# A change to a kernel

A Trainium2 kernel in raw Bass. Each change is traced through the code before it is run; then its result is given, and at the end why.

## The inputs

From the reference program:

~~~python
D_MODEL = 1024
BATCH = 1
SEQ = 512
DEPTH = 2
N_A_LAYERS = DEPTH // 2
N_B_LAYERS = DEPTH - N_A_LAYERS
EPS = 1e-6
CHUNK = 128
A_WIDTH = 2 * D_MODEL
A_GROUP_WIDTH = 256
A_GROUPS = A_WIDTH // A_GROUP_WIDTH
HEAD_DIM = 128
DILATED_GROUPS = ((128, 1), (512, 4), (2048, 16))
N_GROUPS = len(DILATED_GROUPS)
Q_HEADS_PER_GROUP = D_MODEL // HEAD_DIM
KV_HEADS_PER_GROUP = 2
Q_PER_KV = Q_HEADS_PER_GROUP // KV_HEADS_PER_GROUP
N_Q_HEADS = N_GROUPS * Q_HEADS_PER_GROUP
N_KV_HEADS = N_GROUPS * KV_HEADS_PER_GROUP
B_WIDTH = Q_HEADS_PER_GROUP * HEAD_DIM
BAND = 128
DEPTH_2 = 1
HEAD_DIM_2 = 64
FOX_HEADS = 8
DIFF_HEADS = 4
FOX_WIDTH = FOX_HEADS * HEAD_DIM_2
DIFF_WIDTH = DIFF_HEADS * 2 * HEAD_DIM_2
MIX_WIDTH = FOX_WIDTH + DIFF_WIDTH
IN_WIDTH = 3 * FOX_WIDTH + FOX_HEADS + 3 * DIFF_WIDTH
D_FF = ((8 * D_MODEL // 3 + 255) // 256) * 256
BLOCK_Q = 128
_drawn_inputs = setup_inputs
def setup_inputs(seed=0):
    out = dict(first_inputs(seed))
    for name, value in second_inputs(seed + 1).items():
        if name != "x":
            out[name + "_2"] = value
    return out
def setup_inputs(seed=0):
    import zlib
    import numpy as np
    out = dict(_drawn_inputs(seed))
    spreads = {}
    factors = {'a_ada_b': 8.0,
     'a_norm_g': 4.894,
     'a_sgu_g': 8.0,
     'a_b_spatial': 8.0,
     'kv_ada_b': 8.0,
     'kv_norm_g': 8.0,
     'k_norm_g': 8.0,
     'b_ada_b': 8.0,
     'b_norm_g': 8.0,
     'b_q_norm_g': 8.0,
     'ln1_g_2': 42.424,
     'ln2_g_2': 42.761,
     'b_f_2': 192.487,
     'fox_qk_g_2': 59.235,
     'diff_qk_g_2': 64.0,
     'diff_lam_2': 3.196,
     'diff_norm_g_2': 200.0}
    for name, (base, spread) in spreads.items():
        noise = np.random.default_rng([zlib.crc32(name.encode()), seed]).standard_normal(out[name].shape)
        drawn = base * np.exp(spread * noise) if base else spread * noise
        out[name] = __import__('jax').numpy.asarray(drawn.astype(out[name].dtype))
    for name, factor in factors.items():
        out[name] = (out[name] * factor).astype(out[name].dtype)
    return out
~~~

## The kernel

This version passes the check below. Parts that the changes do not touch are left out, as marked.

~~~python
import math
import numpy as np
import concourse.bass as bass
from concourse import mybir
from concourse.alu_op_type import AluOpType as ALU
F32 = mybir.dt.float32
F32R = mybir.dt.float32r
ACT = mybir.ActivationFunctionType
AX = mybir.AxisListType.X
P = 128
TOK = 512
TB = TOK // P
# ... lines 13 to 38 left out
ROWS = [("whole", w) for w in range(W_GU1 + FF_GROUPS[0][2])]
for group, (first, count, whole) in enumerate(FF_GROUPS):
# ... lines 41 to 113 left out
def program(nc, d):
    base = 16512
    top = [base]
    def at(name, shape, off, dt=F32):
        return nc.alloc_sbuf_tensor_at(name, shape, dt, offset=off)
# ... lines 119 to 226 left out
    qk = [[at(f"qk{s}_{n}", [P, TOK], big + (4 * s + n) * 2 * KB) for n in range(4)] for s in range(2)]
# ... lines 228 to 230 left out
    c_rows = [at(f"c_rows{kind}", [P, 4, TOK], big + (24 + 16 * kind) * KB) for kind in range(2)]
    c_row = [c_rows[n % 2][:, n // 2, :] for n in range(8)]
    c_masked = [at(f"c_masked{n}", [P, TOK], big + (32 + 16 * (n % 2) + 2 * (n // 2)) * KB) for n in range(8)]
    cum_dram = nc.dram_tensor("cum_rows", (8, TOK), F32, kind="Internal").ap()
    sq_hi_2, sq_lo_2 = at("sq_hi_2", [P, TOK], T[2], F32R), at("sq_lo_2", [P, TOK], up + 70 * KB, F32R)
    s_2 = [at(f"s_2{s}", [P, 2, TOK], off) for s, off in enumerate((up + 56 * KB, up + 60 * KB, off_blocks))]
# ... lines 237 to 270 left out
    G = [nc.alloc_psum_tensor(f"acc{n}", [P, TOK], F32) for n in range(4)]
# ... lines 272 to 317 left out
    qk2_done, s2_freed, max2_part, exp2_done = sem("qk2_done"), sem("s2_freed"), sem("max2_part"), sem("exp2_done")
    inv2_done, p2_ready, turn2_done, pt2_done, pv2_done = sem("inv2_done"), sem("p2_ready"), sem("turn2_done"), sem("pt2_done"), sem("pv2_done")
# ... lines 320 to 334 left out
    UNITS2 = [(kind, qb) for qb in range(TB) for kind in (2, 0, 1)]
# ... lines 336 to 364 left out
    TURNS = [[(0, P), (1, 0), (1, P), (2, 0)], [(2, P), (3, 0), (3, P)]]
    TURNS += [[(c, lo) for c in pair for lo in (2 * P, 3 * P)] for pair in ((0, 1), (2, 3))]
    def s_reads(u):
        before = sum(2 if kind == 2 else 1 for kind, qb in UNITS2[:u])
        return before, before % 2
    block = nc.Block()
    with block:
        @block.sync
        def _(sp):
# ... lines 374 to 418 left out
            def first_load(half):
                for par in range(2):
                    part = slice(1024 * half, 1024 * half + 1024)
# ... lines 422 to 476 left out
            def tail_load(n):
                used = FF_GROUPS[2][1] * 256 if n >= ROW_OF["whole", W_DOWN[2]] else 2048
                src = weights[bass.ds(n, 1), :, 0:used].rearrange("a p n -> p (a n)")
                kind, before = ROWS[n - 2]
                if kind == "whole":
# ... lines 482 to 492 left out
        def _(pool):
# ... lines 494 to 510 left out
            for e in range(2):
                if e:
                    pool.wait_ge(half_ready, 1)
                part = slice(64 * e, 64 * e + 64)
# ... lines 515 to 537 left out
        def _(act):
# ... lines 539 to 591 left out
            def v_chunk(u, par, first=False):
                n = 2 * u + par - W_V
                for hb in range(2):
                    act.wait_ge(mm_done, 4 * u + 2 * par + hb + 1)
                    if first:
# ... lines 597 to 682 left out
            def head(n, p, mho, attend, project):
# ... lines 684 to 694 left out
                def exps(c):
                    act.wait_ge(max_done, 4 * m + c + 1)
                    lo = P if c == 0 else 0
                    nc.scalar.activation(s_b[c][:, lo:256], s_b[c][:, lo:256], ACT.Exp, bias=row_stat[:, 0, 0, c:c + 1],
# ... lines 699 to 704 left out
                def turn_copy(m, c):
                    act.wait_ge(turn_done, 4 * m + c + 1)
                    ge(act, pv_done, 4 * m + c - 1)
                    width = P * len(TURNS[c])
                    nc.scalar.activation(p_t[c % 2][:, 0:width], (T0, T1)[c % 2][:, 0:width], ACT.Copy).then_inc(pt_act, 1)
# ... lines 710 to 747 left out
            head(0, 0, None, False, True)
            head(1, 1, None, True, True)
            head(2, 0, 0, True, True)
            with act.Fori(2, QH // 2) as i:
                head(2 * i - 1, 1, i - 2, True, True)
                head(2 * i, 0, i - 1, True, True)
            head(QH - 1, 1, QH // 2 - 2, True, True)
            head(QH, 0, QH // 2 - 1, True, False)
# ... lines 756 to 794 left out
            def turn2_copy(n):
                act.wait_ge(turn2_done, n + 1)
                width = (UNITS2[n % 12][1] + 1) * P
                nc.scalar.activation(pt_2[n % 3][:, 0:width], T0[:, 0:width], ACT.Copy).then_inc(pt2_done, 1)
# ... lines 799 to 809 left out
            def spread_load():
                act.wait_ge(cum_stored, 16)
                for kind in range(2):
                    rows = cum_dram.rearrange("(a k) t -> k a t", k=2)[kind]
                    act.dma_start(c_rows[kind][:, :, :], rows.partition_broadcast(P)).then_inc(c_row_loaded, 16)
# ... lines 815 to 823 left out
            for t in range(1, 5):
# ... lines 825 to 827 left out
                for u in range(12):
# ... lines 829 to 835 left out
                    kind, qb = UNITS2[u]
                    width = (qb + 1) * P
                    sets = 2 if kind == 2 else 1
                    act.wait_ge(s2_freed, 16 * a + s_reads(u)[0] + sets)
                    for e in range(sets):
                        ex = nc.scalar.activation(s_2[n % 3][:, e, 0:width], s_2[n % 3][:, e, 0:width], ACT.Exp, scale=-1.0,
# ... lines 842 to 959 left out
            for group, (first, count, whole) in enumerate(FF_GROUPS):
# ... lines 961 to 992 left out
        def _(dve):
# ... lines 994 to 997 left out
            def to_lo(u, par, used=2048):
                dve.wait_ge(hi_done, 2 * u + par - 1)
                ge(dve, lo_done, 2 * u + par - 2)
                hi, lo = weights_at(u, par)
                nc.vector.tensor_tensor(lo[:, 0:used], w_raw[par][:, 0:used], f32(hi[:, 0:used]), ALU.subtract).then_inc(lo_done, 1)
            def to_lo_half(u, par, half):
                dve.wait_ge(hi_done, 2 * u + par - 1)
                dve.wait_ge(lo_done, 2 * u + par - 2)
                part = slice(1024 * half, 1024 * half + 1024)
# ... lines 1007 to 1022 left out
            def add_bias(lo, hi):
                dve.wait_ge(ada_done, hi - FIRST_MODS)
                nc.vector.tensor_tensor(mods[:, lo:hi], mods[:, lo:hi], mod_bias[:, lo:hi], ALU.add).then_inc(mods_ready, 1)
# ... lines 1026 to 1036 left out
            def square_rest(n, hi, full, lo):
                dve.wait_ge(qsq_ready, n)
                nc.vector.tensor_tensor(lo[:, :], full[:, :], f32(hi[:, :]), ALU.subtract).then_inc(qlo_ready, 1)
# ... lines 1040 to 1054 left out
            def x_norm(k, e, first):
# ... lines 1056 to 1061 left out
                dve.wait_ge(hx_start, first + 1)
# ... lines 1063 to 1065 left out
            def h_rest(e, kt, shift, dilate, h=(h_hi, h_lo)):
                dve.wait_ge(hhi_done, 8 * e + kt + 1)
                src, hi, lo = hx[kt % 2][:, :], f32(h[0][:, kt, :]), h[1][:, kt, :]
                if dilate:
                    src, hi, lo = dilated(src), four(hi), four(lo)
                stt(lo, src, mods[:, shift + kt:shift + kt + 1], hi, ALU.add, ALU.subtract).then_inc(hlo_done, 1)
# ... lines 1072 to 1080 left out
            def x_rest(i, m, dilate=False):
                dve.wait_ge(xghi_done, 8 * i + m + 1)
                if dilate:
                    src, hi, lo = dilated(x[:, m, :]), four(f32(h_hi[:, m, :])), four(h_lo[:, m, :])
                else:
                    src, hi, lo = x[:, m, :], f32(xg_hi[:, m, :]), xg_lo[m][:, :]
                stt(lo, src, gscale[:, m:m + 1], hi, ALU.mult, ALU.subtract).then_inc(xglo_done, 1)
# ... lines 1088 to 1097 left out
            def rescale(n, acc, mm, dilate=False):
                dve.wait_ge(mm_done, mm)
# ... lines 1100 to 1103 left out
            def update_x(m, acc, gate, mm, n, dilate=False):
                dve.wait_ge(mm_done, mm)
                xm = dilated(x[:, m, :]) if dilate else x[:, m, :]
                stt(xm, four(acc) if dilate else acc, mods[:, bass.ds(m + gate, 1)], xm, ALU.mult, ALU.add).then_inc(acc_freed, n)
            def up_unit(kt):
# ... lines 1109 to 1113 left out
                pair = slice(2 * kt, 2 * kt + 2)
# ... lines 1115 to 1272 left out
            def head(n, p, mh, mho, attend, project):
# ... lines 1274 to 1276 left out
                first = attend and isinstance(n, int) and n == 1
                later = 0 if first else 1
# ... lines 1279 to 1283 left out
                def z_divide(part, parts):
                    dve.wait_ge(z_part, 2 * n - 1 + later)
                    s = slice(TOK // parts * part, TOK // parts * (part + 1))
# ... lines 1287 to 1291 left out
                def logits(c):
# ... lines 1293 to 1298 left out
                    lo = P if c == 0 else 0
                    stt(s_b[c][:, lo:256], bias_blocks[:, lo:256], slope(0), bank[:, lo:256], ALU.mult, ALU.add)
                    for g in (1, 2):
                        s = slice(P * (g + 1), P * (g + 2))
# ... lines 1303 to 1336 left out
                def weigh(side, c):
                    lo, hi = (P if c == 0 else 0, 256) if side == 0 else (256, TOK)
                    return nc.vector.tensor_scalar(s_b[c][:, lo:hi], s_b[c][:, lo:hi], row_weight[:, 4 * side + c:4 * side + c + 1], None, ALU.mult)
# ... lines 1340 to 1353 left out
                if attend:
# ... lines 1355 to 1359 left out
                    if project:
                        z_divide(0, 2 if first else 1)
                if project:
                    q_rest(0)
                if first:
# ... lines 1365 to 1367 left out
                if project:
                    if not first:
# ... lines 1370 to 1377 left out
                if attend:
# ... lines 1379 to 1382 left out
                    if first:
                        z_divide(1, 2)
                    if project:
                        z_gate(2 if first else 1)
# ... lines 1387 to 1410 left out
                    z_gate(2)
                    dve.wait_ge(acc_freed, 2 * W_OUTB - 16)
            head(0, 0, None, None, False, True)
            head(1, 1, 0, None, True, True)
            head(2, 0, 0, 0, True, True)
            with dve.Fori(2, QH // 2) as i:
                head(2 * i - 1, 1, i - 1, i - 2, True, True)
                head(2 * i, 0, i - 1, i - 1, True, True)
            head(QH - 1, 1, QH // 2 - 1, QH // 2 - 2, True, True)
            head(QH, 0, QH // 2 - 1, QH // 2 - 1, True, False)
            head_output(QH + 1, 1)
            head_rest(QH + 1, 1, QH // 2 - 1)
            gain(3, SCALE_1, G_LN1, 2)
            shift_split(1, SHIFT_1)
            nc.vector.memset(gate_one[:, :], 1.0).then_inc(fgate_dve, 1)
            for c in range(4):
                w = W_OUTB + c
                if c == 3:
                    dve.wait_ge(wfhi_done, 1)
                    nc.vector.tensor_tensor(wf_lo[:, :, 0:8], wf_raw[:, :, :], f32(wf_hi[:, :, 0:8]), ALU.subtract).then_inc(wflo_done, 1)
                for half in range(2):
                    update_x(2 * c + half, G[2 * (w % 2) + half][:, :], GATE_B, 2 * w + half + 1, 1, True)
                    if 0 < 2 * c + half < KT - 1:
                        x_rest(1, 2 * c + half - 1)
                if c < 3:
                    to_lo(*divmod(w + 2, 2))
            x_rest(1, KT - 2)
            u, par = divmod(W_Q2 + 1, 2)
            hi, lo = weights_at(u, par)
            dve.wait_ge(gate_hi_half, 1)
            ge(dve, lo_done, 2 * u + par - 2)
            nc.vector.tensor_tensor(lo[:, 0:1024], w_raw[par][:, 0:1024], f32(hi[:, 0:1024]), ALU.subtract)
            dve.wait_ge(hi_done, 2 * u + par - 1)
            nc.vector.tensor_tensor(lo[:, 1024:2048], w_raw[par][:, 1024:2048], f32(hi[:, 1024:2048]), ALU.subtract).then_inc(lo_done, 1)
            x_rest(1, KT - 1)
            x_norm(N_X2, 3, 1)
            h_split(3, SHIFT_1, False)
            shift_sum(1, 1)
            rescale(2, G[0][:, :], 2 * W_Q2 + 1)
            square_rest(31, sq_hi_2, sq[0], sq_lo_2)
            dve.wait_ge(fgate_act, 1)
            nc.vector.tensor_scalar(gate_min[:, :], T0[0:8, :], bf_col[:, :], 0.0, ALU.add, ALU.min).then_inc(fgate_dve, 1)
            dve.wait_ge(bias_ready, 2)
            dve.wait_ge(acc_freed, 2 * W_Q2 - 15)
            shifted(qk[0][0][:, :], pre[2][:, :], w_shift[:, 0:1], gains[:, 1:2], 3)
            to_lo(*divmod(W_Q2 + 2, 2))
            scale_first(norm2(0, 0), qk[0][0][:, :], qk[0][0][:, :], 1.0)
            newton(norm2(0, 0), 64)
            square_rest(32, sq_hi_2, sq[0], sq_lo_2)
            scale_last(norm2(0, 0), qk[0][0][:, :])
            dve.wait_ge(fgate_act, 3)
            dve.wait_ge(fgate_dve, 2)
            nc.vector.tensor_tensor(gate_log[:, :], gate_ln[:, :], gate_min[:, :], ALU.subtract).then_inc(fgate_dve, 1)
            dve.wait_ge(fgate_dve, 3)
            nc.vector.tensor_tensor_scan(cum[:, :], gate_one[:, :], gate_log[:, :], 0.0, ALU.mult, ALU.add).then_inc(fgate_dve, 1)
            def fox_rest(a):
                dve.wait_ge(mhi_done, 2 * a + 1)
                nc.vector.tensor_tensor(m_lo[:, a, :], AD[:, :], f32(m_hi[:, a, :]), ALU.subtract).then_inc(mlo_done, 1)
            def diff_first(a):
                scale_first(norm_d(a), d_out[:, :], T1[:, :], gains[:, 5:6]).then_inc(diff_freed, 1)
            def diff_last(a):
                newton(norm_d(a), P)
                scale_last(norm_d(a), d_out[:, :])
            def rest2(k):
                square_rest(k - N_2 + 31, sq_hi_2, sq[0], sq_lo_2)
            def diff_rest(a):
                dve.wait_ge(mhi_done, 2 * a + 2)
                nc.vector.tensor_tensor(m_lo[:, 4 + a, :], d_out[:, :], f32(m_hi[:, 4 + a, :]), ALU.subtract).then_inc(mlo_done, 1)
            def least(out, score, bias, start, value):
                return nc.vector.tensor_tensor_reduce(out, score, bias, -1.0, start, ALU.add, ALU.min, value)
            def mask_rows(a):
                mask = consts[:, K_MASK:K_MASK + P].unsqueeze(1).broadcast_to([P, TB, P])
                for kind in range(2):
                    nc.vector.tensor_tensor(c_masked[2 * a + kind][:, :].rearrange("p (b k) -> p b k", b=TB),
                                            c_row[2 * a + kind].rearrange("p (b k) -> p b k", b=TB), mask, ALU.add)\
                        .then_inc(c_masked_done, 1)
            def logits2(n):
                a, u = divmod(n, 12)
                kind, qb = UNITS2[u]
                width = (qb + 1) * P
                before, first = s_reads(u)
                sets = 2 if kind == 2 else 1
                dve.wait_ge(qk2_done, n + 1)
                if kind == 1 and n > 2:
                    dve.wait_ge(turn2_done, n - 2)
                if kind == 2:
                    dve.wait_ge(dist_scaled, a)
                    for e in range(2):
# ... lines 1499 to 1505 stand in the diff
                        start = stat2[:, 0, n % 2, 1:2]
                        least(s[:, below], score[:, below], c_row[head][:, below], FAR, start).then_inc(max2_part, 1)
                    dve.wait_ge(c_masked_done, head + 1)
                    if qb > 0:
                        dve.wait_ge(max2_part, 6 * a + sum(1 for k, b in UNITS2[:u + 1] if k < 2 and b > 0))
                    least(s[:, own], score[:, own], c_masked[head][:, own], start, stat2[:, 0, n % 2, 0:1]).then_inc(s2_freed, 1)
            def weights2(n):
                a, u = divmod(n, 12)
                kind, qb = UNITS2[u]
                width = (qb + 1) * P
                sets = 2 if kind == 2 else 1
                dve.wait_ge(exp2_done, n + 1)
                i0 = 20 * a + u + sum(2 for e in UNITS2[:u] if e[0] == 2)
                nc.vector.reciprocal(stat2[:, 2, n % 2, 0:sets], stat2[:, 1, n % 2, 0:sets]).then_inc(inv2_done, 1)
                dve.wait_ge(inv2_done, i0 + 1)
                p1 = s_2[n % 3][:, 0, 0:width]
                if kind < 2:
                    nc.vector.tensor_scalar(p1, p1, stat2[:, 2, n % 2, 0:1], None, ALU.mult).then_inc(p2_ready, 1)
                else:
                    nc.vector.tensor_scalar(p1, p1, stat2[:, 2, n % 2, 0:1], None, ALU.mult).then_inc(inv2_done, 1)
                    nc.vector.tensor_tensor(lam_inv[:, 0:1], stat2[:, 2, n % 2, 1:2], neg_lam[:, :], ALU.mult).then_inc(inv2_done, 1)
                    dve.wait_ge(inv2_done, i0 + 3)
                    stt(p1, s_2[n % 3][:, 1, 0:width], lam_inv[:, 0:1], p1, ALU.mult, ALU.add).then_inc(p2_ready, 1)
            def head_normed(mi, bank):
                scale_first(norm2(0, mi), qk[0][mi][:, :], bank[:, :], gains[:, 1 + mi:2 + mi]).then_inc(acc_freed, 1)
                if mi == 2:
                    rest2(norm2(0, 3))
                newton(norm2(0, mi), 64)
                scale_last(norm2(0, mi), qk[0][mi][:, :])
            def v2_copy(t, half):
                dve.wait_ge(mm_done, 2 * (W_Q2 + 3 * t) + half + 5)
                nc.vector.tensor_copy(v_2[t % 2][:, 2 * half:2 * half + 2, :], G[half][:, :].rearrange("p (t n) -> p t n", t=2))\
                    .then_inc(acc_freed, 1)
            head_normed(1, G[1])
            rest2(norm2(0, 2))
            to_lo(*divmod(W_Q2 + 3, 2))
            head_normed(2, G[2])
            head_normed(3, G[3])
            for half in range(2):
                v2_copy(0, half)
            dve.wait_ge(c_row_loaded, 32)
            mask_rows(0)
            for t in range(1, 5):
                w0 = W_Q2 + 3 * t
                a = t - 1
                project = t < 4
                for u in range(13):
                    n = 12 * a + u
                    if not project and u == 1:
                        rest2(norm_d(a - 1))
                    if u < 12:
                        logits2(n)
                        if project and u in (4, 6, 8):
                            rest2(norm2(t, u // 2 - 1))
                        if n >= 1:
                            weights2(n - 1)
                    if project and a >= 1 and u == 0:
                        rest2(norm_d(a - 1))
                    if project and u == 2:
                        rest2(norm2(t, 0))
                    if project and u == 10:
                        dve.wait_ge(s2_freed, 16 * a + s_reads(10)[0])
                        nc.vector.tensor_scalar(consts[:, K_DIST:K_DIST + TOK], consts[:, K_DIST:K_DIST + TOK], SLOPES_D[t] / SLOPES_D[a], None,
                                                ALU.mult).then_inc(dist_scaled, 1)
                        mask_rows(t)
                    if project and u in (2, 12):
                        to_lo(*divmod(w0 + (1 if u == 2 else 3), 2))
                    if a >= 1 and u == (1 if project else 2):
                        diff_first(a - 1)
                    if a >= 1 and u == (1 if project else 5):
                        diff_last(a - 1)
                    if a >= 1 and project and u == 4:
                        fox_rest(a - 1)
                    if a >= 1 and u == (4 if project else 8):
                        diff_rest(a - 1)
                    if project and u in (3, 5, 7, 9):
                        mi = u // 2 - 1
                        kn, tile = norm2(t, mi), qk[t % 2][mi][:, :]
                        scale_first(kn, tile, G[mi % 2][:, :], gains[:, 1 + mi:2 + mi]).then_inc(acc_freed, 1)
                        newton(kn, 64)
# ... lines 1586 to 1710 left out
            for group, (first, count, whole) in enumerate(FF_GROUPS):
# ... lines 1712 to 1759 left out
        def _(pe):
            def mm(out, lhsT, rhs, start, stop):
                return nc.tensor.matmul(out, lhsT, rhs, start=start, stop=stop)
            def split(out, parts, n, pieces):
                for kt in pieces:
                    a_hi, a_lo, b_hi, b_lo = parts(kt)
                    mm(out, a_hi, b_hi, kt == 0, False)
                    mm(out, a_hi, b_lo, False, False)
                    last = mm(out, a_lo, b_hi, False, kt == n - 1)
                return last
            def columns(out, par, half, kts, hi, lo_kt, pieces=None):
# ... lines 1771 to 1773 left out
                for kt in pieces or range(kts):
                    a_hi, a_lo = wh[:, kt, P * half:P * half + P], wl[:, kt, P * half:P * half + P]
                    mm(out, a_hi, hi[:, kt, :], kt == 0, False)
                    mm(out, a_hi, lo_kt(kt), False, False)
                    last = mm(out, a_lo, hi[:, kt, :], False, kt == kts - 1)
# ... lines 1779 to 1781 left out
            def rows(out, par, t, lo, n, pieces=range(KT), h=(h_hi, h_lo), w=(wv_hi, wv_lo)):
                wh = w[0][par][:, :].rearrange("p (k n) -> p k n", k=KT)
                wl = w[1][par][:, :].rearrange("p (k n) -> p k n", k=KT)
                s = slice(P * t, P * t + P)
                return split(out, lambda kt: (h[0][:, kt, s], h[1][:, kt, s], wh[:, kt, lo:lo + n], wl[:, kt, lo:lo + n]), KT, pieces)
# ... lines 1787 to 1790 left out
            def add_squares(k, norm, sq=sq):
                pe.wait_ge(sq_added, 6 * k + 6)
                pe.wait_ge(newton_done, norm)
                mm(NB[:, :], ones, sq_sum[:, :], True, False)
                pe.wait_ge(sq_ready, 8 * k + 8)
                mm(NB[:, :], ones, sq[1][:, :], False, True).then_inc(sum_done, 1)
            def xg_lo_of(m):
                return xg_lo[m][:, :]
            def shift_bias(i, par, halves, kts):
# ... lines 1800 to 1802 left out
                for kt in kts:
                    for half in range(halves):
                        s, out = slice(P * half, P * half + P), AD[:, 2 * half:2 * half + 2]
                        mm(out, wh[:, kt, s], sh_pair[:, kt, :], (kt, half) == (0, 0), False)
                        last = mm(out, wl[:, kt, s], sh_pair[:, kt, :], False, (kt, half) == (KT - 1, halves - 1))
# ... lines 1808 to 1823 left out
            def stay_busy(n):
                for _ in range(n):
                    mm(AD[:, :], idle[:, 0:P], idle[:, :], True, True)
            pe.wait_ge(one_ready, 1)
            pe.wait_ge(c_loaded, 16)
            for n in range(2):
                mm(G[n][:, :], one_row[:, :], c_in[:, TOK * n:TOK * n + TOK], True, True).then_inc(c_spread_in, 1)
# ... lines 1831 to 1833 left out
            for i in range(KT // 2):
                pe.wait_ge(sq_added, (1, 2, 4, 6)[i])
                last = mm(NB[:, :], ones, sq_first[2 * i][:, :], i == 0, i == KT // 2 - 1)
            last.then_inc(sum_done, 1)
            stay_busy(16)
            def v_pair(u, first=False):
                for par in range(2):
                    chunk_ready(u, par)
                    for hb in range(2):
                        ge(pe, v_gelu_done, 4 * u + 2 * par + hb - 3)
                        for t in range(2):
                            if first and (par, hb, t) == (0, 0, 0):
                                last = rows_late(G[0][:, 0:256], 0, 0, 256)
                                mm(G[0][:, 256:352], ones_r[:, :], ones_r[:, 0:96], True, True)
# ... lines 1848 to 1851 left out
            for kt in range(KT):
# ... lines 1853 to 1855 left out
                for par in range(2):
                    for t in range(TB):
                        last = mm(FIRST_V[par][t][:, 0:256], h_full[:, kt, P * t:P * t + P], w_first[par][:, kt, :], kt == 0, kt == KT - 1)
                        if kt == KT - 1 and t % 2 == 1:
                            last.then_inc(mm_done, 1)
            def rows_late(out, par, t, n):
                wh = wv_hi[par][:, :].rearrange("p (k n) -> p k n", k=KT)
                wl = wv_lo[par][:, :].rearrange("p (k n) -> p k n", k=KT)
                s = slice(P * t, P * t + P)
                for kt in range(KT):
                    mm(out, h_hi[:, kt, s], wh[:, kt, 0:n], kt == 0, False)
                    mm(out, h_hi[:, kt, s], wl[:, kt, 0:n], False, False)
                for kt in range(KT):
                    h_ready(0, kt)
                    last = mm(out, h_lo[:, kt, s], wh[:, kt, 0:n], False, kt == KT - 1)
# ... lines 1871 to 1874 left out
            def uz_pair(u):
                jj = 2 * u - W_UZ
                for par in range(2):
# ... lines 1878 to 1887 left out
                    for c in range(TB):
                        mixed_c = mm((T0, T1)[par][:, P * c:P * c + P], v_stage[par][:, c, :], ws_t[:, u - W_UZ // 2, :], True, True)
# ... lines 1890 to 1894 left out
            def out_a(u, first=False):
                for par in range(2):
# ... lines 1897 to 1899 left out
                    for piece in (range(KT), range(KT, AT - 2), range(AT - 2, AT)):
                        if first and par == 0:
# ... lines 1902 to 1909 left out
            def sum_squares(k, n, lhs, hi, lo):
                pe.wait_ge(qlo_ready, n)
                pe.wait_ge(newton_done, k)
                mm(NB[:, :], lhs[:, :], hi[:, :], True, False)
                mm(NB[:, :], lhs[:, :], lo[:, :], False, True).then_inc(sum_done, 1)
# ... lines 1915 to 1958 left out
            def head(n, p, attend, project, prior):
# ... lines 1960 to 1963 left out
                def piece(mi):
# ... lines 1965 to 1972 left out
                    first = isinstance(n, int) and n == 0
# ... lines 1974 to 1979 left out
                    for i, kts in enumerate(parts):
                        if first and mi == 0:
# ... lines 1982 to 1995 left out
                def scores(c):
# ... lines 1997 to 2001 left out
                    s = slice(P * c, P * c + P)
                    for b in (c - 1, c):
                        if b >= 0:
                            lo = P * (b - c + 1)
                            mm(bank[:, lo:lo + P], q_n[q][0][:, s], natural(k_t[:, q, :], b), True, True)
                    mm(bank[:, 256:384], q_n[q][1][:, s], k_t[:, 2 + q, s], True, True)
                    mm(bank[:, 384:512], q_n[q][2][:, s], k_t[:, 4 + q, s], True, True).then_inc(qk_done, 1)
                def spread_stats():
                    pe.wait_ge(apart_done, m + 1)
                    mm(T1[:, 0:64], spread, row_apart[:, :, :].rearrange("p c n -> p (c n)"), True, True).then_inc(spread_done, 1)
                def turn(c):
# ... lines 2013 to 2015 left out
                    for b, (tile, lo) in enumerate(TURNS[c]):
                        turned = nc.tensor.transpose((T0, T1)[c % 2][:, P * b:P * b + P], s_b[tile][:, lo:lo + P], ident)
# ... lines 2018 to 2040 left out
                    turn(1)
                if project:
                    piece(3)
                else:
                    early_output(1, (2, 6), 6)
                if attend:
                    if prior:
                        pe.wait_ge(head_out, m)
                    values(m, q, 0)
                    values(m, q, 1)
                    turn(2)
                    turn(3)
                if not project:
                    early_output(1, (3,), 7)
                    early_output(0, (3,), 7)
            def values(m, q, c):
                if isinstance(m, int) and (m, c) == (0, 0):
                    pe.wait_ge(v_placed, 16 * 16)
                pe.wait_ge(pt_act, 4 * m + c + 1)
                for n, (tile, lo) in enumerate(TURNS[c]):
                    weights = p_t[c % 2][:, P * n:P * n + P]
                    if c < 2:
                        last = mm(natural(AD[:, :], tile), v_b[:, tile - 1 + lo // P, P * q:P * q + P], weights, (c, n) == (0, 0), False)
                    else:
                        g = lo // P - 1
                        last = mm(AD[:, P * tile:P * tile + P], v_b[:, tile, P * (2 * g + q):P * (2 * g + q + 1)], weights, False, (c, n) == (3, 3))
                last.then_inc(pv_done, 1)
            def yb_lo_of(kt):
                return yb_lo[:, kt, :]
            def early_output(half, kts, heads):
                chunk_ready(*divmod(W_OUTB, 2))
                if half == 0:
                    pe.wait_ge(acc_freed, 2 * W_OUTB - 17)
                else:
                    pe.wait_ge(z_freed, QH)
                pe.wait_ge(yblo_done, heads)
                columns(G[half][:, :], W_OUTB % 2, half, KT, yb_hi, yb_lo_of, kts)
            head(0, 0, False, True, False)
            head(1, 1, True, True, False)
            head(2, 0, True, True, True)
            with pe.Fori(2, QH // 2) as i:
                head(2 * i - 1, 1, True, True, True)
                head(2 * i, 0, True, True, True)
            head(QH - 1, 1, True, True, True)
            head(QH, 0, True, False, True)
            values(QH - 1, 1, 2)
            values(QH - 1, 1, 3)
            def output(w0, hi, lo_kt, lo_made, rest, early, between=None):
                late = tuple(kt for kt in range(KT) if kt not in early)
                for c, kts in ((1, early), *((0, (kt,)) for kt in rest), (1, late), (2, range(KT)), (3, range(KT))):
                    w = w0 + c
                    if between and c == 1 and kts is early:
                        pe.wait_ge(lo_half_done, 1)
                    else:
                        chunk_ready(*divmod(w, 2))
                    if c == 0:
                        pe.wait_ge(lo_made, KT - len(rest) + rest.index(kts[0]) + 1)
                    for half in range(2):
                        if c >= 2:
                            pe.wait_ge(acc_freed, 2 * w + half - 19)
                        if between and c == 1 and kts is early and half == 0:
                            columns(G[2 * (w % 2) + half][:, :], w % 2, half, KT, hi, lo_kt, kts[:2])
                            between()
                            chunk_ready(*divmod(w, 2))
                            last = columns(G[2 * (w % 2) + half][:, :], w % 2, half, KT, hi, lo_kt, kts[2:])
                        else:
                            last = columns(G[2 * (w % 2) + half][:, :], w % 2, half, KT, hi, lo_kt, kts)
                        if kts is not early and KT - 1 in kts:
                            last.then_inc(mm_done, 1)
            pe.wait_ge(s_freed, 4 * QH)
            output(W_OUTB, yb_hi, yb_lo_of, yblo_done, (7,), (0, 4))
            raw_chunk(1, W_Q2, 1, xg_hi, xg_lo_of, 2 * W_Q2 - 17, 2, N_X2)
            def head_squares(k, lhs):
                sum_squares(k, k - N_2 + 31, lhs, sq_hi_2, sq_lo_2)
            pe.wait_ge(wflo_done, 1)
            pe.wait_ge(half_ready, 2)
            pe.wait_ge(acc_freed, 2 * W_Q2 - 16)
            for kt in range(KT):
                h_ready(3, kt)
                gates = split(T0[:, :], lambda kt: (wf_hi[:, kt, :], wf_lo[:, kt, :], h_hi[:, kt, :], h_lo[:, kt, :]), KT, (kt,))
# ... lines 2121 to 2140 stand in the diff
                for b in range(UNITS2[n % 12][1] + 1):
                    turned = nc.tensor.transpose(T0[:, P * b:P * b + P], s_2[n % 3][:, 0, P * b:P * b + P], ident)
                turned.then_inc(turn2_done, 1)
            def values2(n):
                a, u = divmod(n, 12)
                kind, qb = UNITS2[u]
                if kind == 0:
                    return
                pe.wait_ge(pt2_done, n + 1)
                if u == 2:
                    ge(pe, mlo_done, 2 * a - 1)
                if u == 0:
                    pe.wait_ge(acc_freed, 2 * (W_Q2 + 3 * a) - 10)
                    if a > 0:
                        pe.wait_ge(diff_freed, a)
                q = slice(P * qb, P * qb + P)
                for b in range(qb + 1):
                    s = slice(P * b, P * b + P)
                    if kind == 2:
                        last = mm(T1[:, q], v_2[a % 2][:, b, P:2 * P], pt_2[n % 3][:, s], b == 0, b == qb)
                    else:
                        for e in range(2):
                            half = slice(64 * e, 64 * e + 64)
                            last = mm(AD[half, q], v_2[a % 2][:, b, half], pt_2[(n - 1 + e) % 3][:, s], b == 0, b == qb)
                last.then_inc(pv2_done, 1 if kind == 2 else 2)
            def m_lo_of(kt):
                return m_lo[:, kt, :]
            for mi in (2, 3):
                pe.wait_ge(lo_done, W_Q2)
                for kt in range(KT):
                    last = columns(G[mi][:, :], (W_Q2 + 1) % 2, mi % 2, KT, h_hi, h_lo_of, (kt,))
                    if kt == 1:
                        head_squares(norm2(0, mi - 2), half_r)
                last.then_inc(mm_done, 1)
            pe.wait_ge(lo_done, W_Q2 + 1)
            for mi in (4, 5):
                pe.wait_ge(acc_freed, 2 * W_Q2 + mi - 19)
                for tb in range(2):
                    if (mi, tb) == (5, 0):
                        rows(G[1][:, 0:256], W_Q2 % 2, 2, 0, 256, range(4))
                        head_squares(norm2(0, 3), half_r)
                        last = rows(G[1][:, 0:256], W_Q2 % 2, 2, 0, 256, range(4, KT))
                    else:
                        last = rows(G[mi % 2][:, 256 * tb:256 * tb + 256], W_Q2 % 2, 2 * (mi - 4) + tb, 0, 256)
                    if (mi, tb) == (4, 0):
                        head_squares(norm2(0, 2), half_r)
                last.then_inc(mm_done, 1)
            for t in range(1, 5):
                w0 = W_Q2 + 3 * t
                a = t - 1
                project = t < 4
                for u in range(12):
                    n = 12 * a + u
                    if u == 0:
                        pe.wait_ge(acc_freed, 2 * w0 - 18)
                        pe.wait_ge(rstd_done, norm2(a, 3) + 1)
                    if 3 < n <= 36 and u % 3 == 0:
                        values2(n - 4)
                    if project or u < 2:
                        scores2(n)
                    if n >= 2:
                        turn2(n - 2)
                    if not project and u in (2, 5, 6, 8, 9):
                        scores2(n + 1)
                    if n >= 3 and not (project and u % 3 == 2):
                        values2(n - 3)
                    if not project and u == 3:
                        scores2(n + 1)
                    if project:
                        mi, w = u // 2, w0 + u // 4
                        par = w % 2
                        if u % 4 == 0:
                            pe.wait_ge(lo_done, w - 1)
                        if u == 10 or (u % 2 == 0 and mi < 5):
                            pe.wait_ge(acc_freed, 2 * w0 + mi - 17)
                        for part in range(2):
                            if mi < 4:
                                kt0 = 4 * (u % 2) + 2 * part
                                last = columns(G[mi % 2][:, :], par, mi % 2, KT, h_hi, h_lo_of, (kt0, kt0 + 1))
                            else:
# ... lines 2221 to 2303 left out
            for group, (first, count, whole) in enumerate(FF_GROUPS):
# ... lines 2305 to 2325 left out
                done = first + count
# ... lines 2327 to 2349 left out
def layout(inputs):
# ... lines 2351 to 2358 left out
    def span(w, lo, n=256):
        chunks.append([w[:, :, lo:lo + n]])
    def pair(wa, a, wb, b):
        chunks.append([wa[:, :, a:a + P], wb[:, :, b:b + P]])
    def gate_up(f):
        cols = slice(P * f, P * f + P)
# ... lines 2365 to 2388 left out
    for first, count, whole in FF_GROUPS:
        for f in range(first, first + whole):
            pair(w_gate, P * f, w_up, P * f)
        for f in range(first + whole, first + count):
            gate_up(f)
        for c in range(4):
            span(w_down[:, first:first + count], 256 * c)
# ... lines 2396 to 2409 left out
    arrays.update(weights=weights, ada=np.stack(ada[FIRST_MODS:]), ada_first=ada_first, vecs=np.concatenate(rows, axis=0).T, tiles=tiles, blocks=blocks,
                  x=src["x"][0].T.reshape(KT, P, TOK).transpose(1, 0, 2),
                  spatial=src["a_w_spatial"][0].transpose(2, 0, 1), forget=w_in_2[:, :, 1536:1544])
    return {f"in_{name}": np.ascontiguousarray(a) for name, a in arrays.items()}
def kernel(**inputs):
# ... lines 2415 to 2418 left out
    d = {n[3:]: nc.dram_tensor(n, a.shape, mybir.dt.from_np(a.dtype), kind="ExternalInput").ap() for n, a in arrays.items()}
    d["out"] = nc.dram_tensor("out", (P, KT, TOK), F32, kind="ExternalOutput").ap()
# ... lines 2421 to 2423 left out
~~~

## The check

Each version is built for the chip and then run in the instruction-level simulator with its race detector on. The run must end, and the outputs must be finite and agree with the reference within bounds. A version can fail by a data race, a semaphore race, a deadlock, NaN or inf, wrong values, a read of memory that it has not written, or a refusal by the build. The simulator fills memory that was never written with NaN and refuses most reads of bytes that still belong to an earlier tile. The race detector takes semaphore waits and drains, with what follows from them, as order. Queue order serves between TensorE's matmuls and transposes, except in the row-tile case below; on another engine it does not order a compute instruction's write after an earlier compute instruction's read, whatever the distance. It also counts as data races, when nothing orders them, two engines on one PSUM bank and 32-partition quadrant, reads included; two matmuls from different row tiles of one tiling mode into one bank and quadrant; and two Pool instructions in which different Q7 cores both read or both write the same 16 partitions, the cores being counted from each operand's start partition. A wait on an engine's compute instruction covers its earlier compute instructions. Most reads of SBUF or PSUM bytes last written under another tensor's name are refused, padding included.

## Change 1, to the kernel above

~~~diff
--- before.py
+++ after.py
@@ -1499,7 +1499,8 @@
                         least(s_2[n % 3][:, e, 0:width], G[2 + (first + e) % 2][:, 0:width], consts[:, K_DIST + TOK - width:K_DIST + TOK],
                               FAR, stat2[:, 0, n % 2, e:e + 1]).then_inc(s2_freed, 1)
                 else:
-                    s, score, head = s_2[n % 3][:, 0, :], G[2 + first], 2 * a + kind
+                    lo = 256 if qb < 2 else 0
+                    s, score, head = s_2[n % 3][:, 0, :], G[2 + first][:, lo:lo + width], 2 * a + kind
                     below, own = slice(0, width - P), slice(width - P, width)
                     start = FAR
                     if qb > 0:
@@ -2121,20 +2122,28 @@
                 last = columns(G[1][:, :], W_Q2 % 2, 1, KT, h_hi, h_lo_of, (kt,))
             gates.then_inc(fg_done, 1)
             last.then_inc(mm_done, 1)
+            def score2(a, kind, qb, e, lo):
+                half, width = slice(64 * e, 64 * e + 64), (qb + 1) * P
+                return mm(G[2 + e][:, lo:lo + width], qk[a % 2][kind][half, P * qb:P * qb + P], qk[a % 2][kind + 1][half, 0:width], True, True)
             def scores2(n):
                 a, u = divmod(n, 12)
                 kind, qb = UNITS2[u]
-                if kind == 1:
+                if kind == 1 or (kind == 0 and qb < 2):
                     return
                 before, first = s_reads(u)
                 for e in range(2):
                     if 16 * a + before + e >= 2:
                         pe.wait_ge(s2_freed, 16 * a + before + e - 1)
-                    half = slice(64 * e, 64 * e + 64)
-                    score = mm(G[2 + e][:, 0:(qb + 1) * P], qk[a % 2][kind][half, P * qb:P * qb + P], qk[a % 2][kind + 1][half, 0:(qb + 1) * P],
-                               True, True)
-                    if kind == 0 or e == 1:
-                        score.then_inc(qk2_done, 1)
+                    if qb < 2:
+                        score2(a, 0, qb, e, 256)
+                    else:
+                        score = score2(a, kind, qb, e, 0)
+                        if kind == 0 or e == 1:
+                            score.then_inc(qk2_done, 1)
+                if qb < 2:
+                    for e in range(2):
+                        score = score2(a, 2, qb, e, 0)
+                    score.then_inc(qk2_done, 3)
             def turn2(n):
                 pe.wait_ge(p2_ready, n + 1)
                 ge(pe, pt2_done, n)
~~~

### Trace

1. The diff, hunk by hunk.
 - `logits2`, kinds 0 and 1: `score` becomes `G[2 + first][:, lo:lo + width]`, with `lo = 256` for qb 0 and 1. It touches PSUM G[2] and G[3].
 - New helper `score2(a, kind, qb, e, lo)`: one matmul into `G[2 + e]` from column `lo`, contracting over partitions 64e to 64e+63.
 - `scores2` returns at once for kind 1, and now for kind 0 with qb < 2.
 - For qb < 2 the kind-2 unit also issues the scores of kinds 0 and 1 at column 256, then the kind-2 scores at column 0. The last matmul raises `qk2_done` by 3.
 - For qb >= 2 the old matmuls and increments remain.

2. Unit numbers. `UNITS2` gives u=0 (2,0), 1 (0,0), 2 (1,0), 3 (2,1), 4 (0,1), 5 (1,1), 6 (2,2), 7 (0,2), 8 (1,2), 9 to 11 with qb=3. `before` is 0,2,3,4,6,7,8,10,11,12,14,15, so `first` is 0 for kinds 2 and 0, and 1 for kind 1. Kind 0 reads G[2] and kind 1 reads G[3], which is where `score2(a, 0, qb, e, 256)` puts e=0 and e=1.

3. Do the ranges fit? With qb=1 the width is 256: kind 2 takes columns 0:256 and the early scores take 256:512, exactly one 2 KiB bank. With qb=0 they are 0:128 and 256:384. `score[:, below]` and `score[:, own]` index relative to the slice, so no index leaves the bank. The operands `qk[a % 2][0]` and `[1]` are the same as for the former kind-0 unit. They are read one loop earlier, and at u=0 that is still after `rstd_done` for norm2(a, 3) is waited on.

4. Row tiles and `start`. Each bank receives only one row tile: G[2] from partitions 0-63, G[3] from 64-127. All four matmuls use start True and stop True. The Trainium skill's PSUM page says a `first_mm` matmul clears the bits of the bank and not the data, so the second start leaves columns 256 and up readable. Nothing accumulates there.

5. Can PE overwrite a bank still being read? At u=3, e=0 waits for `s2_freed >= 16a + 3`, which covers both kind-2 reads and the kind-0 read of G[2]. e=1 waits for 16a + 4, which adds the kind-1 read of G[3]. At u=6 the values are 7 and 8, at u=7 they are 9 and 10. At a=1, u=0 they are 15 and 16. Every earlier reader of the bank is covered, and the later kind-2 matmuls follow those waits on PE.

6. Counts on `qk2_done`. Per a: 3 at u=0, 3 at u=3, then 1 and 2 for qb=2 and again for qb=3, total 12. `dve.wait_ge(qk2_done, n + 1)` is always met, from a single engine. In the last pass, `scores2(n + 1)` at u=2 issues unit 3, and the call at u=3 for unit 4 returns. No circular wait appears: unit 3 needs the read of unit 2, whose own `turn2_done` demand is for a turn already issued.

7. What else did the old position of the kind-0 matmuls order? `logits2(n)` also writes `s_2[n % 3]`. Its former tenant, unit n-3, is last read by PE in `turn2(n-3)`: `nc.tensor.transpose(..., s_2[n % 3][:, 0, ...], ident)`. Kind 1 has an explicit guard, `if kind == 1 and n > 2: dve.wait_ge(turn2_done, n - 2)`. Kinds 0 and 2 have none. They relied on `scores2(n)` being issued after `turn2(n-3)`, so that waiting for `qk2_done >= n + 1` covered the transpose. Kind 1 needed the guard because its scores were issued one loop early.

8. Kind 0 with qb < 2 is now in kind 1's position, one loop early, without the guard. Take n=40 (t=4, u=4, s_2[1]). PE loop u=2 issues `turn2(36)` and then `scores2(39)`, whose last matmul takes `qk2_done` to 42. Only in loop u=3 does `turn2(37)` read s_2[1]. DVE at `logits2(40)` waits for 41, which is met before that transpose. Formerly `scores2(40)` stood after `turn2(37)`.

9. Does another wait close n=40? In logits2's kind-0 branch the remaining waits are `c_masked_done` and `max2_part`, both raised by DVE. Between units 38 and 40 DVE runs, among other work, `diff_first` (u=2), `logits2(39)`, then `weights2(38)`. `logits2(39)` waits for the same 42 at most. `weights2(38)` waits for `exp2_done >= 39`, an ACT increment. ACT's placement of `turn2_copy` is in lines left out. It would close the gap only if the copy of unit 37 came before the exp of unit 38. With such an order the explicit kind-1 wait for turn n-3 would already be implied by `weights2(n - 2)`, so that guard argues against it. `turn2(37)` itself waits for `p2_ready >= 38`, given by `weights2(37)`, which orders the transpose after DVE's earlier work and not before `logits2(40)`.

10. Other trips. n=1 has no former tenant. For n=37, `rest2(norm_d(a - 1))` precedes `logits2(37)`; its squares depend on `values2(33)`, issued after `turn2(34)`, so that trip probably closes. n=13 closes likewise through `rest2` at u=0. For n=4 the concerned read is `turn2(1)` in PE loop 3; `scale_first` at DVE u=3 may wait on later PE work, but the placement of those squares is left out. n=16 and 28 have the same shape. n=40 has no such projection beside it.

11. Forecast. Bank ranges, row tiles, freeing counts and `qk2_done` totals all hold. The fault is the lost order between PE's transpose read of `s_2[n % 3]` and DVE's write of the next kind-0 scores there, visible at n=40 and possibly sooner at n=4. It should be reported as a data race; corrupted weights would only follow from it. The remaining doubt is the unseen ACT order.

Verdict before the run: it fails with a data race (chance of passing: 8 in 100).

### Result

The version failed with a data race.

~~~text
RaceCondition: Single-core race (core 0)
WRITE(s_21_201) without proper synchronization with prior op READ(s_21_201) which is PE instruction #4029, but this WRITE is only synchronized with PE instructions through #4028.
Prior Instruction I-10041 :  PE Matmult wait:S[pt2_done]>=1 out=[dt.float32@turn0_set:[[512, 128], [1, 128]]] in=[dt.float32@consts_71_set:[[920, 128], [1, 128]], dt.float32@s_21_201_set:[[1024, 128], [1, 128]]] start_tensor_calc=True stop_tensor_calc=True is_transpose=True tile_size=(128, 128) tile_position=(0, 0)  update:S[turn2_done]++1
Current Instruction I-5203 : DVE TENSOR_TENSOR_REDUCE_ADD_MIN wait:S[qk2_done]>=5 out=[dt.float32@s_21_201_set:[[1024, 128], [1, 128]], dt.float32@stat2_57_set+1:[[12, 128], [1, 1]]] in=[dt.float32@acc2_set+256:[[512, 128], [1, 128]], dt.float32@c_rows0_188_set:[[2048, 128], [1, 128]], 1000000000000000000000000000000, -1] isa_opcode=174 verify=True op_name=TENSOR_TENSOR_REDUCE_ADD_MIN rd1_en=True subdim=0 shape=CustomDveShape.TTSS imm2=0.0 row=1 perf_max=0 stateful=False 
~~~

## Trying a fix

Steps 8 and 10 found this fault. `qk2_done>=5` is `logits2(4)`, writing `s_2[1]` from G[2] at column 256; PE #4029 is `turn2(1)`, whose `turn2_done` increment it never awaits. Early kind-0 units need kind 1's guard, which also closes n=40.

~~~diff
--- before.py
+++ after.py
@@ -1492,5 +1492,5 @@
                 sets = 2 if kind == 2 else 1
                 dve.wait_ge(qk2_done, n + 1)
-                if kind == 1 and n > 2:
+                if (kind == 1 or (kind == 0 and qb < 2)) and n > 2:
                     dve.wait_ge(turn2_done, n - 2)
                 if kind == 2:
~~~

`turn2(n - 3)` brings `turn2_done` to n - 2, so the wait orders the last PE read of `s_2[n % 3]` before the write. For n=4 that turn needs `weights2(1)`, which DVE finishes before `logits2(4)`; n=40 is alike. The old score position stood after the same turn, so a deadlock is unlikely. The early matmuls keep their bank ranges and counts. The remaining risk is another order that left-out lines drew from the old position. Chance of passing: 90 in 100.

The patched version passed the check.

The run confirms that the guard removes the reported race and that no deadlock follows; the patched version was not run on a chip. The patch cures the fault and keeps all the early matmuls and the shared increment. DVE's kind-0 write waits again for a turn that the old score position also covered. At n=13 and 37, which step 10 judged closed or probably closed, the guard may repeat an existing order. Kind 2 needs no such mending.

## Why change 1 failed

The rule that decides the case comes from the message and from the Trainium skill's overview: engines are unsynchronised, and unsynced access to one memory is a real hazard. A wait on PE's count covers PE's instructions up to the one that raised it, and none after. Before the change, the position of `scores2(4)` behind `turn2(1)` protected these lines. On a chip a late transpose could read new scores as weights; whether timing exposes it is not run.

The trace in hindsight. The forecast was right, and by the real cause. Steps 7 and 8 decided it, and both hold on recounting: `qk2_done` goes 3, 6, and 12 per a, and at n=40 it reaches 42 before `turn2(37)`.

Step 8 worked n=40, whereas the checker reported n=4, which step 10 kept open ("may wait on later PE work"). The result settles that nothing closes n=4, the `scale_first` at u=3 included. Steps 9 and 10 rested partly on left-out lines. The message does not name n=16, 28 or 40, so no run showed them racing; the guard of the patched version covers them all.

To carry over. When matmuls are issued earlier on PE, or several units share one increment, list which older PE reads the consumer's wait used to cover through queue position, and check whether a guard on a buffer's reuse names every kind that is now issued early.
